# A change to a kernel

A Trainium2 kernel in Tile. Each change is traced through the code before it is run; then its result is given, and at the end why.

## The inputs

From the reference program:

~~~python
D_MODEL = 1024
BATCH = 1
SEQ = 256
DEPTH = 2
EPS = 1e-6
HG_HEADS = 4
HG_HEAD_DIM = 128
HG_DIM = HG_HEADS * HG_HEAD_DIM
GLA_HEADS = 4
GLA_DK = 64
GLA_DV = 128
GLA_KDIM = GLA_HEADS * GLA_DK
GLA_VDIM = GLA_HEADS * GLA_DV
GLA_RANK = 16
GLA_TAU = 16.0
LA_CHUNK = 64
NSA_HEADS = 8
NSA_KV_GROUPS = 2
NSA_REP = NSA_HEADS // NSA_KV_GROUPS
NSA_DH = 64
NSA_DIM = NSA_HEADS * NSA_DH
NSA_KV_DIM = NSA_KV_GROUPS * NSA_DH
CMP_STRIDE = 16
CMP_BLK = 2 * CMP_STRIDE
CMP_HID = 128
SLC_BLK = 64
N_SEL = 16
WIN = 512
Q_BLOCK = 128
ROPE_THETA = 500000.0
ROT_DIM = NSA_DH // 4
N_BRANCH = 3
FF_DIM = ((8 * D_MODEL // 3 + 255) // 256) * 256
IN_SPLITS = (HG_DIM, HG_DIM, HG_DIM, HG_DIM,
             GLA_KDIM, GLA_KDIM, GLA_VDIM, GLA_RANK, GLA_VDIM,
             NSA_DIM, NSA_KV_DIM, NSA_KV_DIM, NSA_KV_DIM, NSA_KV_DIM, NSA_KV_DIM, NSA_KV_DIM,
             3 * NSA_HEADS,
             N_BRANCH * D_MODEL)
IN_COLS = sum(IN_SPLITS)
GRID_W = 64
CTX_LEN = 256
def setup_inputs(seed=0):
    out = dict(first_inputs(seed))
    for name, value in second_inputs(seed + 1).items():
        if name != "x":
            out[name + "_2"] = value
    return out
def setup_inputs(seed=0):
    import zlib
    import numpy as np
    out = dict(_drawn_inputs(seed))
    spreads = {}
    factors = {'hg_lb': 3.184,
     'hg_norm_g': 4.668,
     'gla_norm_g': 4.327,
     'cmp_pos_k': 8.0,
     'ctx_2': 3.136,
     'norm1_g_2': 5.924,
     'norm2_g_2': 4.432,
     'pool_b_2': 7.49,
     'pool_ls_2': 7.775,
     'attn_qg_2': 8.0,
     'attn_kg_2': 8.0,
     'moe_brg_2': 8.0,
     'moe_bre_2': 8.0}
    for name, (base, spread) in spreads.items():
        noise = np.random.default_rng([zlib.crc32(name.encode()), seed]).standard_normal(out[name].shape)
        drawn = base * np.exp(spread * noise) if base else spread * noise
        out[name] = __import__('jax').numpy.asarray(drawn.astype(out[name].dtype))
    for name, factor in factors.items():
        out[name] = (out[name] * factor).astype(out[name].dtype)
    return out
~~~

## The kernel

This version passes the check below. Parts that the changes do not touch are left out, as marked.

~~~python
import numpy as np
import concourse.bass as bass
import concourse.tile as tile
from concourse import mybir
from concourse.masks import make_identity
F32 = mybir.dt.float32
F32R = mybir.dt.float32r
BF = mybir.dt.bfloat16
I32 = mybir.dt.int32
AF = mybir.ActivationFunctionType
ALU = mybir.AluOpType
AX = mybir.AxisListType
PSUM = bass.MemoryType.PSUM
# ... lines 14 to 18 left out
EPS = 1e-6
# ... lines 20 to 37 left out
def _blocks(w):
    k, m = w.shape[0] // 128, w.shape[1] // 128
    b = w.reshape(k, 128, m, 128).transpose(1, 2, 0, 3).reshape(128, m * k // 16, 2048)
    return b.transpose(1, 0, 2)
# ... lines 42 to 47 left out
def _pack(inp):
# ... lines 49 to 73 left out
    def add(name, a):
        nonlocal off
        VOFF[name] = off
        vs.append(a)
        off += a.shape[1]
    for l in range(2):
# ... lines 80 to 85 left out
        for s in "kv":
            add(f"pos{s}_{l}", g[f"cmp_pos_{s}"][l].reshape(16, 128).T)
    add("fin", _vec(g["final_norm_g"]))
    add("cc", np.stack([g["c_2"].reshape(8, 128).T, g["c_ctx_2"].reshape(8, 128).T], 2).reshape(128, 16))
    for l in range(2):
# ... lines 91 to 94 left out
        add(f"rw_{l}", np.concatenate([_kt(g["moe_wrg_2"][l]), _kt(g["moe_wre_2"][l])], 2).reshape(128, -1))
    add("pb", _vec(g["pool_b_2"][0].reshape(-1)))
# ... lines 97 to 101 left out
    o["ctxT"] = _kt(g["ctx_2"][0].T).reshape(128, -1)
    o["w_mod"] = np.stack([np.stack([_kt(g["w_mod_2"][l][:, c * 256:c * 256 + 256]).reshape(128, -1)
                                     for c in range(24)]) for l in range(2)])
    o["pw"] = g["pool_w_2"][0].reshape(4, 2, 128, 2, 128).transpose(2, 0, 3, 1, 4).reshape(1, 128, -1)
    wq = g["attn_wqkv_2"][0]
# ... lines 107 to 113 stand in the diff
            gu2 = np.concatenate([_kt(g["moe_wg_2"][l, e]), _kt(g["moe_wu_2"][l, e])], 2)
            mo.append(np.stack([gu2[:, :4].reshape(128, -1), gu2[:, 4:].reshape(128, -1),
                                _kt(g["moe_wd_2"][l, e]).reshape(128, -1)]))
    o["moe"] = np.stack(mo).reshape(2, 16, 3, 128, 2048)
    o["vec"] = np.concatenate(vs, 1)
    return {k: np.ascontiguousarray(v) for k, v in o.items()}
def _consts():
# ... lines 121 to 123 left out
    inv = (500000.0 ** (-np.arange(0, 16, 2, dtype=f) / f(16))).astype(f)
    ang = np.arange(T, dtype=f)[:, None] * inv[None]
    cos, sin = np.cos(ang).astype(f), np.sin(ang).astype(f)
    ct = np.ones((128, T), f)
    st = np.zeros((128, T), f)
    R = np.zeros((128, 128), f)
# ... lines 130 to 148 left out
    c["cqk"] = np.stack([np.tile(cm[i * 128:i * 128 + 128], (1, 2)) for i in range(2)], 1).reshape(128, 64)
# ... lines 150 to 153 left out
    c["val"] = (t >= 31).astype(f).reshape(2, 128).T
    sc = np.zeros((128, 4, 64), f)
# ... lines 156 to 158 left out
    c["csel"] = sc.reshape(128, 256)
    pos = np.arange(256)
    inv = (10000.0 ** (-np.arange(0, 32, 2, dtype=f) / f(32))).astype(f)
    rc = np.stack([pos // 64, pos % 64], 1).astype(f)
    ang = rc[..., None] * inv
    cs, sn = np.cos(ang).astype(f), np.sin(ang).astype(f)
    ct = np.zeros((128, 256), f)
    st = np.zeros((128, 256), f)
    R = np.zeros((128, 128), f)
    for h in range(2):
        for ax in range(2):
            b = 64 * h + 32 * ax
            ct[b:b + 16] = cs[:, ax].T
            ct[b + 16:b + 32] = cs[:, ax].T
            st[b:b + 16] = -sn[:, ax].T
            st[b + 16:b + 32] = sn[:, ax].T
            for i in range(16):
# ... lines 176 to 191 stand in the diff
        iv[:, w] = (1.0 / (np.minimum(pos + hw, 256) - np.maximum(pos - hw, 0))).astype(f)
    c["inv"] = iv.reshape(128, 1024)
    c["iota"] = np.tile(np.arange(64, dtype=f)[None], (128, 1))
    c["tok"] = p.astype(f)[:, None]
    c["us"] = (p[:, None] < p[None]).astype(f)
    c["pr"] = np.tile(np.concatenate([np.arange(4, 0, -1), np.arange(16, 0, -1)]).astype(f)[None], (128, 1))
    c["e1"] = np.tile(np.arange(16, dtype=f)[None], (128, 1))
    s2 = np.zeros((128, 2), f)
    for j in range(4):
        for cc in range(2):
            s2[32 * j + cc, cc] = 1
    c["s2"] = s2
    def cat(ks):
        off = {}
        s = 0
        for k in ks:
            off[k] = (s, c[k].shape[1])
            s += c[k].shape[1]
# ... lines 210 to 216 stand in the diff
        self.tc, self.nc, self.a, self.out, self.dbg, self.ctx = tc, tc.nc, a, out, dbg, ctx
        P = lambda name, bufs, **k: ctx.enter_context(tc.tile_pool(name=name, bufs=bufs, **k))
        self.const = P("const", 1)
        self.stg = P("stg", 3)
        self.whp = P("whp", 4)
        self.wlp = P("wlp", 4)
        self.xp = P("xp", 1)
        self.a1 = P("a1", 6)
        self.as_ = P("as", 1)
        self.sm = P("sm", 2)
# ... lines 227 to 237 stand in the diff
        self.a2 = P("a2", 9)
        self.mg = P("mg", 6)
        self.q8 = P("q8", 1)
        self.consts("c1", self.c1)
# ... lines 242 to 248 left out
        for k, (s, w) in a["_off"]["mk"].items():
            t = self.t1()[:, :w]
# ... lines 251 to 256 left out
        nc.scalar.activation(self.lb[:, 0], d, AF.Tanh, scale=0.5)
# ... lines 258 to 268 left out
        z = self.t1()
# ... lines 270 to 277 left out
    def t2(self, dt=F32):
        return self.a2.tile([128, 2, 256], dt, tag="a2", name="a2")
    def t1(self, dt=F32):
        return self.a1.tile([128, 256], dt, tag="a1", name="a1")
    def mm(self):
        return self.pmm.tile([128, 2, 256], F32, tag="mm", name="mm")
    def mx(self):
        return self.pmx.tile([128, 512], F32, tag="mx", name="mx")
    def small(self, shape, tag, dt=F32, bufs=None):
        return self.sm.tile(shape, dt, tag=tag, name=tag, **({"bufs": bufs} if bufs else {}))
# ... lines 288 to 290 left out
    def setup(self):
# ... lines 292 to 295 left out
        self.idf = self.const.tile([128, 128], F32, name="idf")
        make_identity(nc, self.idf)
        self.idr = self.const.tile([128, 128], F32R, name="idr")
# ... lines 299 to 308 left out
        nc.scalar.activation(sg, cc, AF.Tanh, scale=0.5)
        nc.vector.tensor_scalar(sg, sg, 0.5, 0.5, op0=ALU.mult, op1=ALU.add)
        nc.vector.tensor_mul(self.sc[:, :, 0:2], sg, cc)
        self.s2 = self.const.tile([128, 2], F32, name="s2")
# ... lines 313 to 352 left out
    def split_act(self, src, hi, lo, scale=1.0):
        nc = self.nc
        nc.scalar.activation(hi, src, AF.Copy, scale=scale)
        if isinstance(scale, float) and scale == 1.0:
            nc.vector.tensor_sub(lo, src, hi)
        else:
            nc.vector.scalar_tensor_tensor(lo, src, scale, hi, op0=ALU.mult, op1=ALU.subtract)
    def rsqrt(self, v):
        nc = self.nc
        n = v.shape[1]
        t = self.small([128, 16], "rst")[:v.shape[0], :n]
        y = self.small([128, 16], "rsy")[:v.shape[0], :n]
        yi, ti = y.bitcast(I32), t.bitcast(I32)
        nc.vector.tensor_scalar(ti, v.bitcast(I32), 1, None, op0=ALU.logical_shift_right)
        nc.vector.tensor_scalar(yi, ti, -1, 0x5f3759df, op0=ALU.mult, op1=ALU.add)
        for i in range(3):
            nc.vector.tensor_mul(t, y, y)
            nc.vector.scalar_tensor_tensor(t, t, -0.5, v, op0=ALU.mult, op1=ALU.mult)
            nc.vector.scalar_tensor_tensor(v if i == 2 else y, t, 1.5, y, op0=ALU.add, op1=ALU.mult)
        return v
    def rms(self, x, g=None):
        nc = self.nc
        acc = None
        for kt in range(KT):
            sq = self.t1()
            if g is None:
                nc.scalar.activation(sq, x[:, kt], AF.Square)
            else:
                nc.scalar.activation(sq, x[:, kt], AF.Square, scale=g[:, kt:kt + 1])
            if acc is None:
                acc = sq
            else:
                nc.vector.tensor_add(acc, acc, sq)
        ps = self.mx()[:, :2]
# ... lines 387 to 389 left out
    def spread(self, r):
        pb = self.mx()[:, :256]
        for i in range(2):
            self.nc.tensor.matmul(pb[:, i * 128:i * 128 + 128], r[:, i:i + 1].to_broadcast([128, 128]), self.idf,
                                  start=True, stop=True)
        return pb
    def norm(self, x):
        v = self.small([128, 2], "nv")
        self.nc.vector.tensor_scalar(v, self.rms(x), EPS, None, op0=ALU.add)
        return self.spread(self.rsqrt(v))
    def norm_h(self, x, gname):
# ... lines 401 to 404 left out
        for kt in range(KT):
            t = self.t1()
            nc.vector.scalar_tensor_tensor(t, x[:, kt], self.v(gname, kt), r, op0=ALU.mult, op1=ALU.mult)
            self.split_act(t, hh[:, kt], hl[:, kt])
        return [(hh[:, k], hl[:, k]) for k in range(KT)]
    def bc(self, m, n):
        return m.rearrange("p (o t) -> p o t", o=1).to_broadcast([m.shape[0], n, m.shape[1]])
    def pair(self, get, i, h):
# ... lines 413 to 419 stand in the diff
        for hf, (hi, lo) in enumerate(hs):
            for k in range(wide):
                xh, xl = h[hf * wide + k]
                s = slice(k * W, k * W + W)
                for i in range(2):
                    ts = slice(i * 128, i * 128 + 128)
                    first, last = hf == 0 and k == 0, hf * wide + k == KT - 1
# ... lines 427 to 430 left out
    def values(self, l, c, h, scale):
        hs = (z for q in range(2) for z in self.halves(self.a["w_tm"][l, 2 * c + q], 1024))
        V = self.a4.tile([128, 2, 512], F32, tag="a4", name="V")
        for i, ps in enumerate(self.rows(hs, h, 512, 2)):
            self.nc.scalar.activation(V[:, i], ps, AF.Copy, scale=scale)
        return V
    def gates(self, l, c, h):
        nc = self.nc
        hs = (z for q in range(2) for z in self.halves(self.a["w_tm"][l, 2 * c + q], 1024))
        G = self.a4.tile([128, 2, 512], F32, tag="a4", name="G")
        for i, ps in enumerate(self.rows(hs, h, 512, 2)):
            nc.scalar.activation(G[:, i], ps, AF.Tanh, scale=0.5)
            nc.vector.scalar_tensor_tensor(G[:, i], G[:, i], 1.0, ps, op0=ALU.add, op1=ALU.mult)
# ... lines 444 to 449 stand in the diff
        for i, s in ((0, 4), (2, 6), (4, 0), (6, 2)):
            nc.scalar.copy(qk[:, s:s + 2], self.pair(fm, i, h))
        att = self.nsa_keys(l, qk)
        Q = self.t4()
        for c in range(2):
            ps = self.pair(fm, 8 + 2 * c, h)
            q = Q[:, 2 * c:2 * c + 2]
            nc.scalar.activation(q, ps, AF.Tanh, scale=0.5)
            nc.vector.scalar_tensor_tensor(q, q, 1.0, ps, op0=ALU.add, op1=ALU.mult)
        XF = self.t4()
        for c in range(2):
            nc.scalar.copy(XF[:, 2 * c:2 * c + 2], self.pair(fm, 12 + 2 * c, h))
        P = self.hgrn(l, Q, XF)
        ps = self.rows(self.halves(a["w_nv"][l], 1024), h, 256, 4)
        for i in range(2):
            nc.scalar.copy(self.VSW[:, i, :, 0:64], ps[i].rearrange("p (b d) -> p b d", d=64))
        hi, lo = self.split(self.load(a["w_sm"][l], KT * 48)[:, :KT * 48], KT * 48)
        ps = self.mm()[:48, 0]
        for k, (xh, xl) in enumerate(h):
            s = slice(k * 48, k * 48 + 48)
# ... lines 470 to 473 left out
        nc.scalar.activation(gz[:24], ps[:24], AF.Tanh, scale=0.5)
        nc.scalar.copy(gz[32:48], ps[32:48])
        yn = self.nsa_rows(l, att, gz)
        V = self.values(l, 0, h, 0.5)
        G = self.gates(l, 1, h)
        yh = self.lin_out(l, P, V, G, "hgn")
        k = self.t2()
        nc.scalar.copy(k, self.pair(fm, 16, h))
        q = self.t2()
        nc.scalar.activation(q, self.pair(fm, 18, h), AF.Copy, scale=0.125)
        P = self.gla(l, q, k, gz, att[1])
        V = self.values(l, 2, h, 1.0)
        G = self.gates(l, 3, h)
        yg = self.lin_out(l, P, V, G, "gln")
# ... lines 488 to 491 left out
        def gates(mp):
            for b in range(3):
                t = self.mg.tile([128, 2, 256], F32, tag="mg", name="mg")
                nc.scalar.activation(t, self.pair(fm, 20 + 6 * mp + 2 * b, h), AF.Tanh, scale=0.5)
                gate[mp, b] = t
        def branch(mp):
            pss = [self.mx().rearrange("p (j t) -> p j t", j=2) for b in range(3)]
            for j in range(2):
                for b in range(3):
                    self.prod(pss[b][:, j], br, (2 * mp + j) * 12 + 4 * b, ys[4 * b:4 * b + 4])
            acc = gate[mp, 0]
            for b in range(3):
                g = gate[mp, b]
                nc.vector.scalar_tensor_tensor(g, g, 1.0, pss[b], op0=ALU.add, op1=ALU.mult)
# ... lines 506 to 508 left out
            self.split_act(acc, m[:, 0], m[:, 1], 0.5)
            for j in range(2):
                mix.append((m[:, 0, j], m[:, 1, j]))
# ... lines 512 to 515 left out
            branch(mp)
        wo = self.stream(a["w_o"][l])
        for c in range(4):
            ps = self.mm()
# ... lines 520 to 525 stand in the diff
        n = nt * 256 // B
        f = lambda z: z.rearrange("p a b -> p (a b)").rearrange("p (n b) -> p n b", b=B)
        q, k, b = f(q), f(k), f(b)
        r = b[:, :, H - 1:H].to_broadcast([128, n, H])
        res = []
        for w in range(2):
            e = self.t2()
# ... lines 533 to 537 left out
            nc.scalar.activation(ev, ev, AF.Exp, scale=scale)
            nc.vector.tensor_mul(ev, ev, q[:, :, H:] if w == 0 else k[:, :, :H])
            res.append(ev)
        return res
    def cross(self, q, k, b, nt, scale=1.0):
        nc = self.nc
        e = self.t2()
        qe = e.rearrange("p a b -> p (a b)")[:, :nt * 128].rearrange("p (n b) -> p n b", b=128)
        nc.scalar.activation(qe, b[:, :nt, 128:], AF.Exp, scale=scale)
        nc.vector.tensor_mul(qe, qe, q[:, :nt, 128:])
        e = self.t2()
        ke = e.rearrange("p a b -> p (a b)")[:, :nt * 128].rearrange("p (n b) -> p n b", b=128)
        nc.vector.tensor_sub(ke, b[:, :nt, 127:128].to_broadcast([128, nt, 128]), b[:, :nt, :128])
        nc.scalar.activation(ke, ke, AF.Exp, scale=scale)
        nc.vector.tensor_mul(ke, ke, k[:, :nt, :128])
        return qe, ke
    def diag(self, q, k, b, B, nt, tile, scale=1.0):
# ... lines 555 to 557 left out
        X, E = tile(), tile()
# ... lines 559 to 562 left out
        nc.scalar.activation(E, X, AF.Exp, scale=scale)
        nc.scalar.activation(X, X, AF.Exp, scale=-scale)
# ... lines 565 to 569 left out
        nc.scalar.activation(E, E, AF.Exp, scale=-1.0)
        nc.scalar.activation(E, E, AF.Ln, bias=1.0)
    def hgrn(self, l, Q, X):
        nc = self.nc
        E = self.t4()
# ... lines 575 to 577 left out
        nc.vector.tensor_scalar(LF, X, 0.0, None, op0=ALU.min)
# ... lines 579 to 617 left out
        ps = self.mx().rearrange("p (h t) -> p h t", h=4)
# ... lines 619 to 622 left out
    def gla(self, l, q, k, gz, nf):
        nc, a = self.nc, self.a
        ps = self.mx().rearrange("p (j t) -> p j t", j=2)
        E = self.t2()
# ... lines 627 to 643 left out
        for r in range(2):
            rs = slice(64 * r, 64 * r + 64)
# ... lines 646 to 657 left out
    def lin_out(self, l, P, V, G, gname):
# ... lines 659 to 661 left out
        po = []
        for i in range(2):
# ... lines 664 to 672 left out
            sq = self.t2().rearrange("p a b -> p (a b)").rearrange("p (h d) -> p h d", h=4)
# ... lines 674 to 685 left out
        for c in range(2):
            pt = self.mx().rearrange("p (h t) -> p h t", h=2)
# ... lines 688 to 696 left out
    def nsa_keys(self, l, qk):
# ... lines 698 to 703 left out
        for s in ((6, 7), (4, 6), (0, 2), (2, 4)):
            n = s[1] - s[0]
            ps = self.mx().rearrange("p (j t) -> p j t", j=2)[:, :n]
            sl = slice(*s)
# ... lines 708 to 746 left out
        nc.scalar.activation(u, u, AF.Tanh, scale=C1)
        nc.vector.scalar_tensor_tensor(xg, u, 1.0, xg, op0=ALU.add, op1=ALU.mult)
        pt = self.mx()
# ... lines 750 to 763 left out
        MX = self.small([128, 2, 8, 3], "mxt")
# ... lines 765 to 784 left out
        pt = self.mx()
# ... lines 786 to 792 left out
    def nsa_rows(self, l, att, gz):
        nc, a = self.nc, self.a
        qr, NMf = att
        gt = self.small([128, 2, 8, 3], "gt")
        pt = self.mx()[:, :48]
# ... lines 798 to 812 left out
        for j in range(4):
            PT = {}
            for g in range(2):
                r = slice(64 * g, 64 * g + 64)
                for b in range(2):
                    ps = self.mx()
                    row = (j * 2 + g) * 3 + 1 + b
# ... lines 820 to 829 left out
            for i in range(2):
                po = self.mx()[:, :390].rearrange("p (g b d) -> p g b d", g=2, b=3)
# ... lines 832 to 848 left out
        for c in range(2):
            ps = self.mx().rearrange("p (k t) -> p k t", k=2)
            for k in range(2):
                for i in range(2):
                    s = (2 * c + k) * 128
                    nc.tensor.transpose(ps[:, k, i * 128:i * 128 + 128], Yv[:, i, s:s + 128], self.idf)
            y = self.a4.tile([128, 2, 2, 256], F32R, tag="a4", name="y")
            self.split_act(ps, y[:, 0], y[:, 1])
            for k in range(2):
                ys.append((y[:, 0, k], y[:, 1, k]))
        return ys
    def ffn(self, l, x):
# ... lines 861 to 864 left out
        for m in range(22):
# ... lines 866 to 868 left out
            s = self.t1()
            nc.scalar.activation(s, ps[:, 0], AF.Tanh, scale=0.5)
            nc.vector.scalar_tensor_tensor(s, s, 1.0, ps[:, 0], op0=ALU.add, op1=ALU.mult)
            nc.vector.tensor_mul(s, ps[:, 1], s)
            self.split_act(s, t[:, 0, m % 2], t[:, 1, m % 2], 0.5)
            hid.append((t[:, 0, m % 2], t[:, 1, m % 2]))
        dn = self.stream(a["w_dn"][l])
        for mp in range(4):
            ps = self.mm()
            for j in range(2):
                self.prod(ps[:, j], dn, (2 * mp + j) * 22, hid)
            nc.vector.tensor_add(x[:, 2 * mp:2 * mp + 2], x[:, 2 * mp:2 * mp + 2], ps)
    def pools2(self, ctx):
        P = lambda name, bufs, **k: ctx.enter_context(self.tc.tile_pool(name=name, bufs=bufs, **k))
# ... lines 883 to 888 stand in the diff
        nc, a = self.nc, self.a
        for c in range(c0, c1):
            ps = self.pad.tile([128, 512], F32, tag="ad", name="ad")
            for hf in range(2):
                w = self.load2(a["w_mod"][l, c][:, hf * 1024:hf * 1024 + 1024]).rearrange("p (k n) -> p k n", k=4)
                for k in range(4):
                    nc.tensor.matmul(ps[32 * k:32 * k + 32, :256], self.sc[:, hf * 4 + k], w[:, k], start=hf == 0,
                                     stop=hf == 1)
            S = self.as_.tile([128, 256], F32, tag="as", name="as")
            nc.scalar.copy(S, ps[:, :256])
            p2 = ps[:, 256:]
            for j in range(2):
                nc.tensor.matmul(p2[:, 2 * j:2 * j + 2], S[:, j * 128:j * 128 + 128], self.s2, start=True, stop=True)
            nc.vector.tensor_add(self.MV[:, l, 2 * c:2 * c + 2], p2[:, :4].rearrange("p (j c) -> p j c", c=2),
                                 self.v(f"bm_{l}", 2 * c, 2).rearrange("p (j o) -> p j o", o=1).to_broadcast([128, 2, 2]))
    def mv(self, l, which, seg):
        return self.MV[:, l, which * 8:which * 8 + 8, seg]
    def gain(self, l, gname, which, seg):
        G = self.small([128, 8], "gain")
        self.nc.vector.scalar_tensor_tensor(G, self.mv(l, which, seg), 1.0, self.v(gname, 0, 8), op0=ALU.add,
                                            op1=ALU.mult)
        return G
    def modulate(self, x, l, gname, which, seg, sink, r=None, pre=None):
# ... lines 912 to 918 left out
        for kt in range(KT):
            t = self.t1()
            nc.vector.scalar_tensor_tensor(t, x[:, kt], G[:, kt:kt + 1], r, op0=ALU.mult, op1=ALU.mult)
            sink(kt, t, sh[:, kt:kt + 1])
    def e8(self, dt=F32):
        return self.b8.tile([128, 8, 256], dt, tag="b8", name="b8")
    def e4(self, shape, dt=F32):
        return self.b4.tile(shape, dt, tag="b4", name="b4")
    def pool(self, x, seg, r=None, pre=None, done=None):
# ... lines 928 to 931 left out
        nc.vector.tensor_mul(A[:, 1], self.v("pb", 0, 8), A[:, 0])
# ... lines 933 to 959 left out
        for g in range(4):
# ... lines 961 to 963 left out
            for j in range(2):
                kt = 2 * g + j
# ... lines 966 to 968 left out
    def first(self, w, prio, tag):
        nc = self.nc
        n, m = w.shape[1], w.shape[2]
        mx = self.small([128, 2, 1], "f_" + tag + "m")
        oh = self.small([128, 2, 16], "f_" + tag + "o")[:, :, :m]
        m2 = self.small([128, 2, 1], "f_" + tag + "n")
        nc.vector.tensor_reduce(mx, w, axis=AX.X, op=ALU.max)
        nc.vector.tensor_tensor(oh, w, mx.to_broadcast([128, n, m]), op=ALU.is_equal)
        nc.vector.tensor_mul(oh, oh, self.bc(prio, n))
        nc.vector.tensor_reduce(m2, oh, axis=AX.X, op=ALU.max)
        nc.vector.tensor_tensor(oh, oh, m2.to_broadcast([128, n, m]), op=ALU.is_equal)
        return mx, oh
    def route(self, l, hT, seg, per):
        nc = self.nc
        S = self.small
        rw = self.v(f"rw_{l}", 0, 160).rearrange("p (k n) -> p k n", k=8)
        ps = self.mx()[:, :40].rearrange("p (t n) -> p t n", n=20)
# ... lines 986 to 995 left out
        nc.vector.tensor_reduce(gw, eg, axis=AX.X, op=ALU.add)
# ... lines 997 to 1000 left out
        e4 = lambda z: z.rearrange("p t (g e) -> p t g e", e=4)
        b4 = lambda z: z.rearrange("p t (g o) -> p t g o", o=1).to_broadcast([128, 2, 4, 4])
# ... lines 1003 to 1015 left out
        sel = S([128, 2, 16], "sel")
# ... lines 1017 to 1028 left out
        nc.vector.scalar_tensor_tensor(pm, pv, 1.0, sel, op0=ALU.add, op1=ALU.mult)
        nc.vector.tensor_scalar(pm, pm, -1.0, None, op0=ALU.add)
        sl = S([128, 2, 16], "sl")
        nc.vector.scalar_tensor_tensor(sl, self.bc(self.c["e1"], 2), float(per), pv, op0=ALU.mult, op1=ALU.add)
# ... lines 1033 to 1042 left out
    def every_expert(self, l, hT, R, eb, base):
# ... lines 1044 to 1054 left out
        for e in range(16):
            wg = [self.load(a["moe"][l, e, c]).rearrange("p (k n) -> p k n", k=4) for c in range(2)]
            wd = self.load(a["moe"][l, e, 2]).rearrange("p (k n) -> p k n", k=2)
            for t in range(2 * n):
# ... lines 1059 to 1067 left out
                pt = self.mx()[:, :256]
# ... lines 1069 to 1072 left out
                for q in range(2):
                    po = self.mx()
# ... lines 1075 to 1079 left out
        for seg, r in enumerate(R):
# ... lines 1081 to 1086 left out
                nc.vector.tensor_scalar(tmp, self.c["tok"], float(r0), None, op0=ALU.add)
                nc.vector.tensor_copy(r["si"][:, 0, i], tmp)
    def moe(self, l, xs, fin):
        nc, a = self.nc, self.a
        n = len(xs)
        per = 64 * n
        hT, R = [], []
        for seg, x in enumerate(xs):
# ... lines 1095 to 1110 left out
        tok = []
        for seg in range(n):
# ... lines 1113 to 1135 left out
        for seg in range(n):
# ... lines 1137 to 1146 left out
    def quad_all(self, l, quad, tok, Dt, eb):
        nc, a = self.nc, self.a
        X = [[self.b8.tile([128, 4, 4, 2, 64], F32R, tag="b8", name="xg") for w in range(2)] for hf in range(2)]
# ... lines 1150 to 1159 left out
        for el in range(4):
# ... lines 1161 to 1175 left out
            pt = self.mx()[:, :256]
# ... lines 1177 to 1180 left out
            po = [self.mx() for q in range(2)]
# ... lines 1182 to 1192 left out
    def quad_few(self, l, quad, tok, Dt, eb):
        nc, a = self.nc, self.a
        X = self.b8.tile([128, 8, 4, 64], F32, tag="b8", name="xg")
        for kp in range(4):
# ... lines 1197 to 1203 left out
        for pr in range(2):
# ... lines 1205 to 1217 left out
            pt = self.mx()[:, :256]
            for j in range(2):
                nc.tensor.transpose(pt[:, j * 128:j * 128 + 128], s[:, j * 128:j * 128 + 128], self.idf)
            h = self.t1()
            nc.scalar.activation(h, pt, AF.Copy, scale=0.5)
            po = [self.mx() for q in range(2)]
            for k in range(2):
                w = [self.quarter(a["moe"][l, e0 + i, 2][:, k * 1024:k * 1024 + 1024]) for i in range(2)]
                for q in range(2):
                    for i in range(2):
                        nc.tensor.matmul(po[q][64 * i:64 * i + 64], h[:, k * 128 + 64 * i:k * 128 + 64 * i + 64],
                                         w[i][:, q * 512:q * 512 + 512], start=k == 0, stop=k == 1)
            eo = self.e4([128, 1024])
            for q in range(2):
                nc.scalar.copy(eo[:, q * 512:q * 512 + 512], po[q])
# ... lines 1233 to 1239 left out
    def attn(self, x, xc):
        nc, a = self.nc, self.a
        hs = []
        for seg, xx in enumerate((x, xc)):
            th, tl = self.e8(F32R), self.e8(F32R)
            def sink(kt, t, sh, th=th, tl=tl):
                nc.scalar.activation(th[:, kt], t, AF.Identity, bias=sh)
                nc.vector.scalar_tensor_tensor(tl[:, kt], t, sh, th[:, kt], op0=ALU.add, op1=ALU.subtract)
            self.modulate(xx, 1, "m1_1", 0, seg, sink)
            hs.append([(th[:, k], tl[:, k]) for k in range(KT)])
        tabs = {"q": [self.c["cos2"], self.c["sin2"]]}
        t = self.t2()
        tabs["k"] = [t[:, 0], t[:, 1]]
# ... lines 1253 to 1261 stand in the diff
                self.prod(ps[:, 1 - seg], qkw, 8 * m, hs[seg])
# ... lines 1263 to 1370 stand in the diff
            ps = self.pair(wo, 2 * c, os)
            for j in range(2):
# ... lines 1373 to 1389 stand in the diff
        nc.gpsimd.memset(z, 0.0)
        self.eb = []
        for l, n in ((0, 2), (1, 1)):
            eb = self.dr.tile([16 * 64 * n + n * 256, 1024], F32, name=f"eb{l}")
# ... lines 1394 to 1396 left out
            self.eb.append(eb)
# ... lines 1398 to 1400 left out
        nc.vector.tensor_copy(self.usb, self.c["us"])
        self.on1 = self.c2.tile([128, 128], F32, name="on1")
        nc.vector.memset(self.on1, 1.0)
        xc = self.c2.tile([128, KT, 256], F32, name="xc")
        nc.sync.dma_start(xc, a["ctxT"].rearrange("p (k t) -> p k t", k=KT))
        def done():
            for kt in range(KT):
                nc.vector.scalar_tensor_tensor(x[:, kt], x[:, kt], self.v("fin", kt), r[0], op0=ALU.mult, op1=ALU.mult)
# ... lines 1409 to 1412 left out
        def fin0(t, y):
            seg, i = t // 2, t % 2
            for q in range(2):
                ps = self.mm().rearrange("p a b -> p (a b)")
                for k in range(4):
                    s = slice((q * 4 + k) * 128, (q * 4 + k) * 128 + 128)
                    nc.tensor.transpose(ps[:, k * 128:k * 128 + 128], y[:, s], self.idf)
                for k in range(4):
                    kt = q * 4 + k
# ... lines 1422 to 1429 left out
        xt = self.e8().rearrange("p a b -> p (a b)").rearrange("p (i n) -> p i n", i=2)
        for i in range(2):
            for q in range(2):
                ps = self.mm().rearrange("p a b -> p (a b)")
                for k in range(4):
                    nc.tensor.transpose(ps[:, k * 128:k * 128 + 128], x[:, q * 4 + k, i * 128:i * 128 + 128], self.idf)
                nc.scalar.copy(xt[:, i, q * 512:q * 512 + 512], ps)
        g2r = self.c2.tile([128, 1024], F32, name="g2r")
        for q in range(2):
            ps = self.mm().rearrange("p a b -> p (a b)")
            for k in range(4):
                t = self.t1()[:, :128]
                nc.vector.tensor_scalar(t, self.idf, self.mv(1, 5, 0)[:, q * 4 + k:q * 4 + k + 1], None, op0=ALU.mult)
                nc.tensor.matmul(ps[:, k * 128:k * 128 + 128], self.on1, t, start=True, stop=True)
            nc.scalar.copy(g2r[:, q * 512:q * 512 + 512], ps)
# ... lines 1445 to 1449 left out
    def run(self):
# ... lines 1451 to 1453 left out
        with ExitStack() as c1:
            self.pools1(c1)
            nc.sync.dma_start(x, self.a["xT"].rearrange("p (k t) -> p k t", k=KT))
            for l in range(2):
                self.mixer(l, x)
# ... lines 1459 to 1465 stand in the diff
        nc.vector.tensor_scalar(v[:, 0], self.rms(x), EPS, None, op0=ALU.add)
        nc.vector.tensor_copy(ss, self.rms(x, fin))
        self.rsqrt(v[:, 0])
        nc.vector.tensor_mul(ss, ss, v[:, 0])
        nc.vector.tensor_mul(ss, ss, v[:, 0])
        nc.vector.tensor_scalar(v[:, 1], ss, EPS, None, op0=ALU.add)
        self.rsqrt(v[:, 1])
# ... lines 1473 to 1478 left out
def kernel(**inputs):
# ... lines 1480 to 1484 left out
    for k, (v, o) in _consts().items():
        arrays[k], off[k] = v, o
    nc = bacc.Bacc("TRN2", target_bir_lowering=False, num_devices=1)
    a = {k: nc.dram_tensor(f"in_{k}", v.shape, mybir.dt.from_np(v.dtype), kind="ExternalInput").ap()
# ... lines 1489 to 1495 stand in the diff
    return np.asarray(r.results[0]["out_0"]).reshape(_OUT)
~~~

## The check

Each version is built for the chip and then run in the instruction-level simulator with its race detector on. The run must end, and the outputs must be finite and agree with the reference within bounds. A version can fail by a data race, a semaphore race, a deadlock, NaN or inf, wrong values, a read of memory that it has not written, or a refusal by the build. The simulator fills memory that was never written with NaN and refuses most reads of bytes that still belong to an earlier tile. Tile gives a tile its slot at its first write; tiles of one tag take their slots in the order in which the code first writes them, while other ready work may be reordered; a deadlock over slots is found when the kernel is built.

## Change 1, to the kernel above

~~~diff
--- before.py
+++ after.py
@@ -107,7 +107,7 @@
     hq = np.arange(1024).reshape(2, 2, 4, 64).transpose(0, 2, 1, 3).reshape(-1)
     o["wqk"] = _blocks(np.concatenate([wq[:, 1024:1280], wq[:, hq]], 1))
     o["wv"] = _kt(wq[:, 1280:]).reshape(128, -1)
-    o["awo"] = _blocks(g["attn_wo_2"][0])
+    o["awo"] = _blocks(g["attn_wo_2"][0][hq])
     mo = []
     for l in range(2):
         for e in range(16):
@@ -176,16 +176,9 @@
                 R[b + 16 + i, b + i] = 1
                 R[b + i, b + 16 + i] = 1
     c["cos2"], c["sin2"], c["rot2"] = ct, st, R
-    q16 = np.zeros((128, 8, 16), f)
-    for m in range(8):
-        for h in range(2):
-            q16[64 * h:64 * h + 64, m, 2 * m + h] = 1 / 64
-    c["q16"] = q16.reshape(128, 128)
-    b16 = np.zeros((128, 8, 128), f)
-    for m in range(8):
-        for h in range(2):
-            b16[2 * m + h, m, 64 * h:64 * h + 64] = 1
-    c["b16"] = b16.reshape(128, 1024)
+    sel = np.zeros((128, 2), f)
+    sel[:64, 0] = sel[64:, 1] = 1 / 64
+    c["sel"] = sel
     iv = np.zeros((128, 4, 256), f)
     for w in range(4):
         hw = 2 ** w
@@ -210,7 +203,7 @@
         return np.ascontiguousarray(np.concatenate([c[k] for k in ks], 1).astype(f)), off
     mk = ["aqk", "akq", "cqk", "ckq"]
     b1 = ["cos", "sin", "rot", "m16", "mca", "val", "csel"]
-    b2 = ["cos2", "sin2", "rot2", "q16", "b16", "inv", "iota", "tok", "us", "pr", "e1", "s2"]
+    b2 = ["cos2", "sin2", "rot2", "sel", "inv", "iota", "tok", "us", "pr", "e1", "s2"]
     return {"c1": cat(b1), "c2": cat(b2), "mk": cat(mk)}
 class Prog:
     def __init__(self, tc, a, out, ctx, dbg=None):
@@ -227,11 +220,12 @@
         self.dr = P("dr", 1, space=bass.MemoryType.DRAM)
         self.pmm = P("pmm", 3, space=PSUM)
         self.pmx = P("pmx", 4, space=PSUM)
-        self.pad = P("pad", 1, space=PSUM)
+        self.todo = []
         self.setup()
     def pools1(self, ctx):
         P = lambda name, bufs, **k: ctx.enter_context(self.tc.tile_pool(name=name, bufs=bufs, **k))
         self.c1 = P("c1", 1)
+        self.pad = P("pad", 1, space=PSUM)
         self.st2 = P("st2", 3)
         self.hp = P("hp", 1)
         self.a4 = P("a4", 11)
@@ -413,7 +407,12 @@
         ps = self.mm()
         for j in range(2):
             self.prod(ps[:, j], get, 8 * i + 8 * j, h)
+        self.fill()
         return ps
+    def fill(self):
+        if self.todo:
+            l, c = self.todo.pop(0)
+            self.adaln(l, c, c + 1)
     def rows(self, hs, h, W, wide):
         nc = self.nc
         ps = [self.mm().rearrange("p a b -> p (a b)")[:, :W] for i in range(2)]
@@ -444,6 +443,7 @@
         return G
     def mixer(self, l, x):
         nc, a = self.nc, self.a
+        self.todo = [(l, c) for c in range(24)]
         h = self.norm_h(x, f"n1_{l}")
         fm = self.stream(a["w_fm"][l])
         qk = self.q8.tile([128, 8, 256], F32, tag="q8", name="qk")
@@ -520,6 +520,8 @@
             for j in range(2):
                 self.prod(ps[:, j], wo, (2 * c + j) * 8, mix)
             nc.vector.tensor_add(x[:, 2 * c:2 * c + 2], x[:, 2 * c:2 * c + 2], ps)
+        while self.todo:
+            self.fill()
     def level(self, q, k, b, B, nt, scale=1.0):
         nc = self.nc
         H = B // 2
@@ -883,6 +885,7 @@
         self.c2 = P("c2", 1)
         self.b8 = P("b8", 8)
         self.b4 = P("b4", 5)
+        self.pmo = P("pmo", 1, space=PSUM)
         self.a2 = P("a2b", 5)
         self.consts("c2", self.c2)
     def adaln(self, l, c0, c1):
@@ -1253,9 +1256,17 @@
         for nm in ("k", "q"):
             for i, s in enumerate(tabs["q"]):
                 nc.vector.tensor_scalar(tabs[nm][i], s, self.v(nm + "g", i), None, op0=ALU.mult)
+        half = lambda g: slice(64 * g, 64 * g + 64)
+        KA = self.b8.tile([128, 2, 2, 512], F32R, tag="b8", name="KA")
+        KB = self.b8.tile([128, 2, 2, 512], F32R, tag="b8", name="KB")
+        for g in range(2):
+            z = self.e4([128, 2, 512])
+            nc.gpsimd.memset(z[half(1 - g)], 0.0)
+            nc.gpsimd.memset(z[64 - 64 * g:65 - 64 * g], 1.0)
+            nc.scalar.copy(KB[half(1 - g), :, g], z[half(1 - g)])
         qkw = self.stream(a["wqk"])
         kk = self.e8()[:, :4].rearrange("p a b -> p (a b)").rearrange("p (m s t) -> p m s t", m=2, s=2)
-        pr = self.mx()
+        pr = self.mx()[:, :16].rearrange("p (t m g) -> p t m g", m=2, g=2)
         for m in range(2):
             ps = self.mm()
             for seg in range(2):
@@ -1263,108 +1274,121 @@
             sq = self.t2()
             nc.scalar.activation(sq, ps, AF.Square)
             nc.scalar.copy(kk[:, m], ps)
-            nc.tensor.matmul(pr[:4], self.c["q16"][:, m * 16:m * 16 + 4], sq, start=m == 0, stop=m == 1)
-        r = self.t2().rearrange("p a b -> p (a b)")
-        self.headrms(pr[:4], r[:4])
+            sv = sq.rearrange("p a (i t) -> p (a i) t", i=2)
+            for t in range(4):
+                nc.tensor.matmul(pr[:, t, m], sv[:, t], self.c["sel"], start=True, stop=True)
+        r = self.headrms(pr, 16).rearrange("p (t m g) -> p t m g", m=2, g=2)
+        KL = self.b4.tile([128, 2, 512], F32R, tag="b4", name="KL")
         for m in range(2):
             p1 = self.mx()[:, :256]
             nc.tensor.matmul(p1, self.c["rot2"], kk[:, m, 1], start=True, stop=True)
-            p2 = self.mx().rearrange("p (s t) -> p s t", s=2)
-            nc.tensor.matmul(p2, self.c["b16"][:4, m * 128:m * 128 + 128], r[:4], start=True, stop=True)
+            p2 = self.mx()
+            for t in range(4):
+                self.wide(p2[:, t * 128:t * 128 + 128], r[:, t, m])
             t = self.t1()
             nc.vector.tensor_mul(t, p1, tabs["k"][1])
             nc.vector.tensor_mul(kk[:, m, 1], kk[:, m, 1], tabs["k"][0])
             nc.vector.tensor_add(kk[:, m, 1], kk[:, m, 1], t)
             nc.vector.tensor_scalar(kk[:, m, 0], kk[:, m, 0], self.v("kg", 0), None, op0=ALU.mult)
-            nc.vector.tensor_mul(kk[:, m], kk[:, m], p2)
-        kr = self.b4.tile([128, 2, 512], F32R, tag="b4", name="kr")
-        nc.scalar.copy(kr, kk.rearrange("p m s t -> p m (s t)"))
-        V = self.b4.tile([128, 4, 4, 65], F32, tag="va", name="va", bufs=1)
-        nc.gpsimd.memset(V[:, :, :, 64:65], 1.0)
+            kf = kk[:, m].rearrange("p s t -> p (s t)")
+            nc.vector.tensor_mul(kf, kf, p2)
+            for g in range(2):
+                h = half(g)
+                nc.scalar.copy(KA[h, m, g], kf[h])
+                nc.scalar.copy(KB[h, m, g], KA[h, m, g])
+                nc.vector.tensor_sub(KL[h, m], kf[h], KA[h, m, g])
+        for g in range(2):
+            nc.gpsimd.dma_start(KA[half(1 - g), :, g], KL[half(g)])
+        V = self.b4.tile([128, 4, 256], F32, tag="b4", name="va")
         wv = list(self.halves(a["wv"], 1024))
         for seg in range(2):
             for i, ps in enumerate(self.rows(wv, hs[seg], 256, 4)):
-                nc.scalar.copy(V[:, 2 - 2 * seg + i, :, 0:64], ps.rearrange("p (h d) -> p h d", d=64))
-        q = self.e8()
-        pr = self.mx()
+                nc.scalar.copy(V[:, 2 - 2 * seg + i], ps)
+        oh, ol = self.e8(F32R), self.e8(F32R)
+        QQ = [self.b8.tile([128, 2, 2, 2, 256], F32R, tag="b8", name="QQ") for _ in range(2)]
+        z = self.t2()
+        nc.gpsimd.memset(z, 0.0)
+        for t in QQ:
+            for g in range(2):
+                nc.scalar.copy(t[half(1 - g), 1, :, g], z[half(1 - g)])
         for c in range(4):
+            QA, QB = QQ[c % 2][:, 0], QQ[c % 2][:, 1]
             ps = self.pair(qkw, 2 * c + 2, hs[0])
-            sq = self.t2()
+            sq, q = self.t2(), self.t2()
             nc.scalar.activation(sq, ps, AF.Square)
-            nc.scalar.copy(q[:, 2 * c:2 * c + 2], ps)
-            for j in range(2):
-                m = 2 * c + j
-                nc.tensor.matmul(pr[:16, :256], self.c["q16"][:, m * 16:m * 16 + 16], sq[:, j], start=m == 0, stop=m == 7)
-        r = self.t2().rearrange("p a b -> p (a b)")
-        self.headrms(pr[:16, :256], r[:16, :256])
-        qr = self.e8(F32R)
-        for c in range(4):
-            sl = slice(2 * c, 2 * c + 2)
+            nc.scalar.copy(q, ps)
+            pr = self.mx()[:, :8].rearrange("p (i m g) -> p i m g", m=2, g=2)
+            for m in range(2):
+                for i in range(2):
+                    nc.tensor.matmul(pr[:, i, m], sq[:, m, i * 128:i * 128 + 128], self.c["sel"], start=True, stop=True)
+            r = self.headrms(pr, 8).rearrange("p (i m g) -> p i m g", m=2, g=2)
             p1 = self.mx().rearrange("p (j t) -> p j t", j=2)
-            nc.tensor.matmul(p1, self.c["rot2"], q[:, sl], start=True, stop=True)
+            nc.tensor.matmul(p1, self.c["rot2"], q, start=True, stop=True)
             p2 = self.mx().rearrange("p (j t) -> p j t", j=2)
-            for j in range(2):
-                m = 2 * c + j
-                nc.tensor.matmul(p2[:, j], self.c["b16"][:16, m * 128:m * 128 + 128], r[:16, :256], start=True, stop=True)
-            t = self.t2()
-            nc.vector.tensor_mul(t, p1, self.bc(tabs["q"][1], 2))
-            nc.vector.tensor_mul(q[:, sl], q[:, sl], self.bc(tabs["q"][0], 2))
-            nc.vector.tensor_add(q[:, sl], q[:, sl], t)
-            nc.vector.tensor_mul(q[:, sl], q[:, sl], p2)
-            nc.scalar.copy(qr[:, sl], q[:, sl])
-        MX = self.small([128, 2, 16], "amx", bufs=1)
-        for i in range(2):
-            for m in range(8):
+            for m in range(2):
+                for i in range(2):
+                    self.wide(p2[:, m, i * 128:i * 128 + 128], r[:, i, m])
+            nc.vector.tensor_mul(sq, p1, self.bc(tabs["q"][1], 2))
+            nc.gpsimd.tensor_mul(q, q, self.bc(tabs["q"][0], 2))
+            nc.vector.tensor_add(q, q, sq)
+            nc.vector.tensor_mul(q, q, p2)
+            for g in range(2):
+                h = half(g)
+                nc.scalar.copy(QA[h, :, g], q[h])
+                nc.vector.tensor_sub(QB[h, :, g], q[h], QA[h, :, g])
+                nc.gpsimd.dma_start(QA[half(1 - g), :, g], QA[h, :, g])
+            MX = self.small([128, 2, 2, 2], "amx")
+            for m in range(2):
+                for i in range(2):
+                    pss = [self.mx() for g in range(2)]
+                    for g in range(2):
+                        h = half(g)
+                        nc.tensor.matmul(pss[g], QA[h, m, g, i * 128:i * 128 + 128], KA[h, c // 2, g], start=True, stop=True)
+                    for g in range(2):
+                        nc.vector.tensor_reduce(MX[:, i, m, g:g + 1], pss[g], axis=AX.X, op=ALU.max)
+            pt = self.mx().rearrange("p (m t) -> p m t", m=2)
+            for m in range(2):
+                for i in range(2):
+                    for g in range(2):
+                        o = 64 - 64 * g
+                        nc.tensor.matmul(pt[o:o + 1, m, i * 128:i * 128 + 128], MX[:, i, m, g:g + 1], self.idf, start=True,
+                                         stop=True)
+            for g in range(2):
+                o = 64 - 64 * g
+                nc.scalar.activation(QB[o:o + 1, :, g], pt[o:o + 1], AF.Copy, scale=-1.0)
+            po = self.mm()
+            su = self.pmo.tile([128, 256], F32, tag="su", name="su")
+            for m in range(2):
+                PT = [self.e4([128, 4, 256]) for g in range(2)]
+                for kp in range(2):
+                    pss = [self.mx().rearrange("p (k t) -> p k t", k=2) for g in range(2)]
+                    for k in range(2):
+                        s = slice((2 * kp + k) * 128, (2 * kp + k) * 128 + 128)
+                        for g in range(2):
+                            nc.tensor.matmul(pss[g][:, k], KA[:, c // 2, g, s], QA[:, m, g], start=True, stop=False)
+                            nc.tensor.matmul(pss[g][:, k], KB[:, c // 2, g, s], QB[:, m, g], start=False, stop=True)
+                    for g in range(2):
+                        nc.scalar.activation(PT[g][:, 2 * kp:2 * kp + 2], pss[g], AF.Exp, scale=0.125)
+                for kt in range(4):
+                    for g in range(2):
+                        kv = (c // 2) * 2 + g
+                        nc.tensor.matmul(po[half(g), m], V[:, kt, kv * 64:kv * 64 + 64], PT[g][:, kt], start=kt == 0,
+                                         stop=kt == 3)
+                for kt in range(4):
+                    for g in range(2):
+                        o = 64 * m + 32 * g
+                        nc.tensor.matmul(su[o:o + 32], self.on1[:, :32], PT[g][:, kt], start=kt == 0, stop=kt == 3)
+            rc = self.t1()
+            nc.vector.reciprocal(rc, su)
+            pb = self.mx().rearrange("p (m t) -> p m t", m=2)
+            for m in range(2):
                 for g in range(2):
-                    rs = slice(64 * g, 64 * g + 64)
-                    ps = self.mx()
-                    nc.tensor.matmul(ps, qr[rs, m, i * 128:i * 128 + 128], kr[rs, m // 4], start=True, stop=True)
-                    nc.vector.tensor_reduce(MX[:, i, 2 * m + g:2 * m + g + 1], ps, axis=AX.X, op=ALU.max)
-        pt = self.mx()
-        for i in range(2):
-            nc.tensor.transpose(pt[:16, i * 128:i * 128 + 128], MX[:, i], self.idf)
-        NM = self.t1(F32R)
-        z = self.t1()
-        nc.gpsimd.memset(z, 0.0)
-        nc.scalar.copy(NM, z)
-        nc.scalar.activation(NM[:16], pt[:16, :256], AF.Copy, scale=-1.0)
-        O = self.e8().rearrange("p a b -> p (a b)").rearrange("p (i h d) -> p i h d", i=2, d=64)
-        for m in range(8):
-            PT = []
-            for g in range(2):
-                rs = slice(64 * g, 64 * g + 64)
-                P = self.e4([128, 4, 256])
-                for kp in range(2):
-                    ps = self.mx().rearrange("p (k t) -> p k t", k=2)
-                    for k in range(2):
-                        kt = 2 * kp + k
-                        row = 2 * m + g
-                        nc.tensor.matmul(ps[:, k], kk[rs, m // 4, kt // 2, (kt % 2) * 128:(kt % 2) * 128 + 128], q[rs, m],
-                                         start=True, stop=False)
-                        nc.tensor.matmul(ps[:, k], self.idr[:, row:row + 1].to_broadcast([128, 128]), NM, start=False,
-                                         stop=True)
-                    nc.scalar.activation(P[:, 2 * kp:2 * kp + 2], ps, AF.Exp, scale=0.125)
-                PT.append(P)
-            po = self.mx()[:, :260].rearrange("p (i g d) -> p i g d", i=2, g=2)
-            for i in range(2):
-                for g in range(2):
-                    kv = (m // 4) * 2 + g
-                    for kt in range(4):
-                        nc.tensor.matmul(po[:, i, g], PT[g][:, kt, i * 128:i * 128 + 128], V[:, kt, kv], start=kt == 0,
-                                         stop=kt == 3)
-            w = self.small([128, 2, 2, 1], "aw")
-            nc.vector.reciprocal(w, po[:, :, :, 64:65])
-            ov = O[:, :, (m // 4) * 8:(m // 4) * 8 + 8].rearrange("p i (g r) d -> p i g r d", r=4)[:, :, :, m % 4]
-            nc.vector.tensor_mul(ov, po[:, :, :, 0:64], w.to_broadcast([128, 2, 2, 64]))
-        oh, ol = self.e8(F32R), self.e8(F32R)
-        Of = O.rearrange("p i h d -> p i (h d)")
-        for c in range(4):
-            ps = self.mx().rearrange("p (k t) -> p k t", k=2)
-            for k in range(2):
-                for i in range(2):
-                    s = (2 * c + k) * 128
-                    nc.tensor.transpose(ps[:, k, i * 128:i * 128 + 128], Of[:, i, s:s + 128], self.idf)
-            self.split_act(ps, oh[:, 2 * c:2 * c + 2], ol[:, 2 * c:2 * c + 2])
+                    o = 64 * m + 32 * g
+                    nc.tensor.matmul(pb[half(g), m], self.idf[:, o:o + 1].to_broadcast([128, 64]), rc, start=True, stop=True)
+            O = self.t2()
+            nc.scalar.copy(O, po)
+            nc.vector.tensor_mul(O, O, pb)
+            self.split_act(O, oh[:, 2 * c:2 * c + 2], ol[:, 2 * c:2 * c + 2])
         wo = self.stream(a["awo"])
         os = [(oh[:, k], ol[:, k]) for k in range(KT)]
         for c in range(4):
@@ -1373,17 +1397,14 @@
                 kt = 2 * c + j
                 nc.vector.scalar_tensor_tensor(x[:, kt], ps[:, j], self.mv(1, 2, 0)[:, kt:kt + 1], x[:, kt], op0=ALU.mult,
                                                op1=ALU.add)
-    def headrms(self, ps, out):
-        nc = self.nc
-        n, w = out.shape
-        v, y = (self.t2().rearrange("p a b -> p (a b)")[:n, :w] for _ in range(2))
-        nc.vector.tensor_scalar(v, ps, EPS, None, op0=ALU.add)
-        nc.vector.tensor_scalar(out.bitcast(I32), v.bitcast(I32), 1, None, op0=ALU.logical_shift_right)
-        nc.vector.tensor_scalar(y.bitcast(I32), out.bitcast(I32), -1, 0x5f3759df, op0=ALU.mult, op1=ALU.add)
-        for i in range(3):
-            nc.vector.tensor_mul(out, y, y)
-            nc.vector.scalar_tensor_tensor(out, out, -0.5, v, op0=ALU.mult, op1=ALU.mult)
-            nc.vector.scalar_tensor_tensor(out if i == 2 else y, out, 1.5, y, op0=ALU.add, op1=ALU.mult)
+    def wide(self, out, r):
+        for g in range(2):
+            self.nc.tensor.matmul(out[64 * g:64 * g + 64], r[:, g:g + 1].to_broadcast([128, 64]), self.idf, start=True,
+                                  stop=True)
+    def headrms(self, ps, n):
+        v = self.small([128, 16], "hv")[:, :n]
+        self.nc.vector.tensor_scalar(v, ps.rearrange("p a b c -> p (a b c)"), EPS, None, op0=ALU.add)
+        return self.rsqrt(v)
     def block2(self, x, r, pre):
         nc, a = self.nc, self.a
         z = self.e4([128, 1024])
@@ -1459,7 +1480,6 @@
                 self.dump(f"mix{l}", x)
                 self.ffn(l, x)
                 self.dump(f"x{l}", x)
-                self.adaln(l, 0, 24)
         fin = self.v("fin", 0, 8)
         v = self.small([128, 2, 2], "fv")
         ss = self.small([128, 2], "fs")
@@ -1489,7 +1509,7 @@
          for k, v in arrays.items()}
     a["_off"] = off
     out = nc.dram_tensor("out_0", (T, D), F32, kind="ExternalOutput").ap()
-    with tile.TileContext(nc) as tc:
+    with tile.TileContext(nc, schedule_with_timeline_sim=True) as tc:
         with ExitStack() as ctx:
             Prog(tc, a, out, ctx).run()
     r = run_bass_kernel_spmd(nc, [{f"in_{k}": v for k, v in arrays.items()}], core_ids=[0])
~~~

### Trace

1. The hunks in order.
- `awo` rows are permuted by `hq`.
- Constants `q16`/`b16` go and `sel` [128,2] arrives in `c2`.
- `pad` (one PSUM bank) moves into `pools1`; `self.todo` is added.
- `pair` calls `fill`, which runs one `adaln`; `mixer` fills and drains `todo`.
- `pools2` gains `pmo` (one bank).
- `attn`: new KA, KB, QQ (tag b8), KL, V, z, PT (tag b4), `sel` statistics, transposed attention output, `su`.
- `headrms` is rewritten and `wide` is new.
- The `adaln` call leaves `run`; TileContext gets `schedule_with_timeline_sim=True`.

2. PSUM banks. Phase 1 has pmm 3 + pmx 4 + pad 1 = 8. Phase 2 has 3 + 4 + pmo 1 = 8, with `pad` given back when `c1` exits. `su` is [128,256] F32, 1 KiB, which fits a bank. Could `adaln` run in phase 2, where `pad` is gone? `while self.todo: self.fill()` empties the list inside each mixer, so `pair` in `attn` finds it empty.

3. `adaln` inside `pair`. `todo` holds (l,0)..(l,23), popped from the front, so every MV column of both layers is written before `mv` reads it. `self.sc` comes from `setup`; `st2` and `pad` live in `pools1`, opened before the mixer. Each call takes one pad and one `as` tile and ends their use itself, so the single slots cannot hold up a cycle. `fill` comes after `prod` has closed its groups in `ps`; pad is another bank.

4. Weight order. `hq` has order (a, r, g, d). Query block 4a+r then carries head half g at partitions 64g..64g+63, and its key group is `kv = (c // 2) * 2 + g`. Output row kt=2c+m, partition 64g+d is feature `hq[kt*128+64g+d]`, and `attn_wo[hq]` puts that very row there. The permutation agrees.

5. Key statistics. `sv` is [128,4,128] with index (segment, i). `pr[:, t, m]` takes 2 columns; t=0..3 and m=0,1 fill all 16 columns that `headrms(pr, 16)` reads. Each is one matmul with start and stop, and by the Trainium skill's PSUM page `first_mm` clears bits, not data, so neighbouring columns survive. `rsqrt(v)` gets [128,16], and its last round writes v. `wide` gives `out[64g+j, n] = r[n, g]`, and p2 columns t*128 match `kf` columns s*256+i*128.

6. Operands of the score product. Who writes each half of KA and KB? For g=0: KA rows 0–63 by `KA[h, m, g]`, rows 64–127 by the DMA from KL for both m. KB rows 0–63 copy KA; rows 64–127 come from z: zeros, then row 64 set to 1. For g=1 the halves swap, with the one at row 0. z's other half is neither written nor read. The DMAs are issued from GpSimd, where the skill's DMA page allows the cast that a float32r destination implies.

7. Query side. QA half g is the rounded q; the other half is its DMA copy. QB half g is the remainder; the other half is zeros from t2 z, with row o=64-64g overwritten by -max. The two matmuls sum to khi·qhi + klo·qhi + khi·qlo − max. For c=0 and c=1 both QQ tiles have had zeros; c=2 and c=3 rewrite half g and row o only, so the other zeros stand. No row is unwritten.

8. Maxima. `pss[g]` contracts 64 rows into its own bank, so the two row tiles of one pair do not share a bank. `pt[o:o+1, m, ...]` has M=1 at partition 64 or 0; m and i cover [2,256], all that the activation reads. The maximum leaves out the low parts, but the same value is subtracted for every key of a query and cancels; exp stays near or below 1.

9. Output groups in `po`. `po[half(g), m]`: g=0 uses quadrants 0–1 and g=1 uses 2–3, so their interleaved groups are independent. Could m=1's start clear bits while m=0 is open? In code order m=0's kt=3 comes first. m=1's first product needs m=1's exps, whose score banks come from the 4 pmx slots after m=0's are taken and released; m=0's exps are therefore ahead, and its matmuls have earlier code position.

10. Sums. `o = 64 * m + 32 * g` gives 0, 32, 64, 96, 32 rows each: four separate quadrants, all 128 rows of `su` written before `reciprocal`. `pb` picks row o by `idf[:, o:o+1]`, one finished group per half and m. `on1` is written in `block2`, in printed lines that precede loading `xc`, which attention takes as its context.

11. b8 slots, 8 of 8 KiB. KA, KB, QQ are 2048 words, 8 KiB. First writes: hs (4), KB, kk, KA make 7, then QQ0 is 8. QQ1, oh and ol need three releases: kk ends in the key loop, and the two hs[1] tiles end with V's seg 1. All precede, so 2+2+2+2 = 8 holds during the query loop. The two remaining hs[0] tiles are read until c=3's `pair`, and none further is needed.

12. b4 slots, 5 of 4 KiB. z, z, KL end early; V stays, and two pairs of PT make 5. In a2b (5), z ends after zeroing, then sq, q, O per c. PSUM in the loop: two pss at a time, and pr, p1, p2 at most three. No cycle shows.

13. Operand legality. `nc.gpsimd.tensor_mul(q, q, ...)` has SBUF operands only. `tensor_mul(O, O, pb)` and `(q, q, p2)` take one PSUM input each. `tensor_sub(KL[h, m], kf[h], KA[h, m, g])` has both inputs at the same start partition, so the VectorE quadrant hazard does not arise. V is [128,4,256], with kv*64 slices within 256.

14. Weighing. The riskiest accesses are the half-tile DMA fills of KA/QA and the po bank shared by m=0 and m=1; steps 6 and 7 close the first by writer, and the code order in step 9 closes the second. The scheduler flag's effects are not shown by the printed lines. The slot count of exactly 8 holds with the releases named in step 11. Forecast: it should pass.

Verdict before the run: it passes the check (chance of passing: 82 in 100).

### Result

The version passed the check.

## Why change 1 passed

A near version was refused by the build:

~~~text
ValueError: Not enough space for pool "a2b" with 10 kb per partition, max_allocated=0 in MemoryType.SB. There was 3.59375 kb per partition left
  Pool allocated at kernel.py:884
  line 1508, in kernel: with ExitStack() as ctx:
~~~

From that version to this one (the hunks that bear on the fault; 4 others are left out):

~~~diff
--- before.py
+++ after.py
@@ -886,5 +886,4 @@
         self.b8 = P("b8", 8)
         self.b4 = P("b4", 5)
-        self.qp = P("qp", 2)
         self.pmo = P("pmo", 1, space=PSUM)
         self.a2 = P("a2b", 5)
@@ -1307,9 +1306,12 @@
                 nc.scalar.copy(V[:, 2 - 2 * seg + i], ps)
         oh, ol = self.e8(F32R), self.e8(F32R)
+        QQ = [self.b8.tile([128, 2, 2, 2, 256], F32R, tag="b8", name="QQ") for _ in range(2)]
+        z = self.t2()
+        nc.gpsimd.memset(z, 0.0)
+        for t in QQ:
+            for g in range(2):
+                nc.scalar.copy(t[half(1 - g), 1, :, g], z[half(1 - g)])
         for c in range(4):
-            QA = self.qp.tile([128, 2, 2, 256], F32R, tag="QA", name="QA")
-            QB = self.qp.tile([128, 2, 2, 256], F32R, tag="QB", name="QB")
-            z = self.t2()
-            nc.gpsimd.memset(z, 0.0)
+            QA, QB = QQ[c % 2][:, 0], QQ[c % 2][:, 1]
             ps = self.pair(qkw, 2 * c + 2, hs[0])
             sq, q = self.t2(), self.t2()
~~~

The rule is in the message: a pool's bytes per partition must fit in what the other pools leave of the partition. In the near version `self.qp = P("qp", 2)` held tags QA and QB. One tile `[128, 2, 2, 256]` F32R is 4 KiB per partition, so two tags with two slots took 16 KiB. `a2b` (5 tiles of 2 KiB) then needed 10 KiB where 3.59 was left, 6.41 short.

This version removes `qp` and takes `QQ = [self.b8.tile([128, 2, 2, 2, 256], ...) for _ in range(2)]`: two 8 KiB tiles from the eight slots `b8` already reserves. By that count 19.59 KiB stand free before `a2b` and 9.59 after it.

The price is slot pressure in `b8`. Written in order are four `hs` tiles, KB, kk, KA and the first QQ: eight. The second QQ, `oh` and `ol` need three releases. They come from kk, last read in the key loop, and the two `hs[1]` tiles, last read by `self.rows(wv, hs[seg], 256, 4)` at seg 1. The query loop then holds exactly eight: two each of `hs[0]`, K, QQ and output. The zero halves written once survive, since each trip rewrites only half g and row `o`.

On a chip. No chip run of this version is shown, and a pass in the simulator leaves that open.

The trace in hindsight. The forecast was right. Step 11 is the one that bears on this repair: its slot count, recounted, is eight tiles with three releases. No step's conclusion is shown false, but step 9 overreaches: with four pmx slots, m=1's first pair of score tiles waits for only two of m=0's four to be released, so the slots alone do not put all of m=0's exps ahead. The gap is bytes: no step adds up SBUF, the limit at which the near version was refused. Against the earlier passing kernel the printed lines free space: `q16` and `b16` held 1152 columns, 4608 bytes, and the old `va` slot 4160, while `sel` adds 8. Step 9's printed order holds, since two TensorE writes to one bank of one tile get queue order, and step 14 left the scheduler flag open; the result settles the flag for the simulator only. Step 10 leaned on partly left-out lines for when attention is called.

To carry over. When scratch tiles are moved from their own pool into a shared tag, add up the pool bytes saved, then count the shared tag's live tiles in first-write order and name the last access that frees each slot needed.
